# Two-layer trunk mixing delta-rule, differential, convolution and memory-attention branches

A Trainium2 kernel in Tile, and a series of changes to it. Each change is traced through the code, then its result is given.

The kernel streams weight quarters from DRAM, splits each into a high and a low F32R part on the scalar and vector engines, and runs three matmul products per block into one of two `pp` PSUM tiles. `run_jobs` walks the quarters in order and calls `tick` between them, so that generator tasks emit evacuations, norms, branch work and output stores among the matmuls. Most SBUF intermediates are tiles of one tag, `t`, which shares `NSLOT` slots; the split activations live in sixteen `h0` and sixteen `h1` buffers. Dependencies on tiles order the engines and DMAs. Python-side flags such as `ready`, `kv_done` and the `st` dictionaries decide when an instruction is emitted.

## The inputs

The reference program's inputs, by name, type and shape:

~~~text
x_prompt: float32 [1, 256, 2048]
x_sample: float32 [1, 512, 2048]
mem_prompt: float32 [1, 256, 2048]
mem_sample: float32 [1, 256, 2048]
norm_pre: float32 [2, 2048]
norm_post: float32 [2, 2048]
norm_mem: float32 [2, 2048]
w_in: float32 [2, 2048, 7184]
gdn_conv: float32 [2, 5, 1536]
gdn_A_log: float32 [2, 2, 4]
gdn_dt_bias: float32 [2, 2, 4]
gdn_norm: float32 [2, 128]
diff_lambda: float32 [2, 4, 64]
diff_norm: float32 [2, 128]
conv_w: float32 [2, 3, 512]
w_mem_kv: float32 [2, 2048, 1024]
w_out: float32 [2, 2048, 2048]
~~~

## The kernel

This version passes the check below. Parts that the changes do not touch are left out, as marked.

~~~python
import math
from contextlib import ExitStack
import numpy as np
import concourse.bass as bass
import concourse.tile as tile
from concourse import mybir
F32 = mybir.dt.float32
F32R = mybir.dt.float32r
I32 = mybir.dt.int32
AF = mybir.ActivationFunctionType
ALU = mybir.AluOpType
AX = mybir.AxisListType
PSUM = bass.MemoryType.PSUM
DRAM = bass.MemoryType.DRAM
P = 128
D = 2048
KT = D // P
NS, NP = 512, 256
T = NS + NP
NCH = T // P
DEPTH = 2
NMEM = 256
EPS = 1e-6
GROUPS = ((0, NS, 0, 4), (NS, NP, 4, 2))
COL = dict(aq=0, ak=512, av=1024, az=1552, bq=2064, bk=2576, bv=3088, bz=3600,
           cb=4112, cc=4624, cx=5136, cz=5648, mq=6160, mz=6672)
DECO, BETO = 1536, 1544
PARTS = dict(A=("ak", "aq", "av", "az"), B=("bq", "bk", "bv", "bz"), C=("cc", "cx", "cb", "cz"), M=("mq", "mz"))
def unit_order():
    u = [(p, h) for h in range(3) for g in "ABCM" for p in PARTS[g]]
    return u + [(p, 3) for p in PARTS["A"] + PARTS["B"] + ("cc", "cx", "mq", "mz", "cb", "cz")]
UNITS = unit_order()
UIDX = {u: i for i, u in enumerate(UNITS)}
NU = len(UNITS)
YORD = [0, 4, 8, 12, 1, 5, 9, 13, 2, 6, 10, 14, 3, 7, 15, 11]
NSLOT = 24
class Job:
    def __init__(self, src, segs, out, done=None, ready=None, wscale=None, start=None):
        self.src, self.segs, self.out, self.done, self.ready = src, segs, out, done, ready
        self.wscale, self.start = wscale, start
        self.w = [None] * 4
class Task:
    def __init__(self, gen):
        self.gen, self.need, self.wait = gen, 0, 0
class Trunk:
    def __init__(self, ctx, tc, io):
        self.ctx, self.tc, self.nc, self.io = ctx, tc, tc.nc, io
        self.uid = 0
        self.cst = ctx.enter_context(tc.tile_pool(name="cst", bufs=1))
        self.hp = ctx.enter_context(tc.tile_pool(name="hp", bufs=KT))
        self.wp = ctx.enter_context(tc.tile_pool(name="wp", bufs=3))
        self.sm = ctx.enter_context(tc.tile_pool(name="sm", bufs=2))
        self.pp = ctx.enter_context(tc.tile_pool(name="pp", bufs=2, space=PSUM))
        self.ps = ctx.enter_context(tc.tile_pool(name="ps", bufs=4, space=PSUM))
        self.dr = ctx.enter_context(tc.tile_pool(name="dr", bufs=2, space=DRAM))
        self.tasks = []
        self.jobs = []
    def nm(self, s):
        self.uid += 1
        return f"{s}_{self.uid}"
    def small(self, m, tag, bufs=None):
        return self.sm.tile([P, m], F32, tag=tag, name=self.nm(tag), bufs=bufs)
    def psl(self):
        return self.ps.tile([P, 512], F32, tag="s", name=self.nm("s"))
    def ppt(self):
        return self.pp.tile([P, 1024], F32, tag="pp", name=self.nm("pp"))
    def sc(self, name="t"):
        return self.wk.tile([P, 774], F32, tag="t", name=self.nm(name), bufs=NSLOT)
    def sc3(self, name="t"):
        return self.sc(name)[:, :T].rearrange("p (n c) -> p n c", n=NCH)
    def hslot(self, g):
        return self.hp.tile([P, 2, GROUPS[g][1]], F32R, tag=f"h{g}", name=self.nm(f"h{g}"))
    def spawn(self, gen, front=False):
        t = Task(gen)
        if front:
            self.tasks.insert(0, t)
        else:
            self.tasks.append(t)
    def tick(self):
        room = 4
        for t in list(self.tasks):
            if t.wait > 0:
                t.wait -= 1
                continue
            if t.need > room:
                continue
            room -= t.need
            try:
                r = next(t.gen)
            except StopIteration:
                self.tasks.remove(t)
                continue
            t.need, t.wait = r if isinstance(r, tuple) else (r or 0, 0)
    def until(self, cond):
        n = 0
        while not cond():
            self.tick()
            n += 1
            assert n < 2000, "a task waits for something that never comes"
    def wload(self, i):
        if i < len(self.quarters):
            job, q = self.quarters[i]
            rf = self.wp.tile([P, 4, P], F32, tag="raw", name=self.nm("raw"))
            self.nc.sync.dma_start(rf, job.src[:, 4 * q:4 * q + 4, :])
            job.w[q] = rf
    def wsplit(self, i):
        if i >= len(self.quarters):
            return
        nc = self.nc
        job, q = self.quarters[i]
        rf = job.w[q]
        hi = self.wp.tile([P, 4, P], F32R, tag="hi", name=self.nm("hi"))
        lo = self.wp.tile([P, 4, P], F32R, tag="lo", name=self.nm("lo"))
        if job.wscale is None:
            nc.scalar.copy(hi, rf)
            nc.vector.tensor_tensor(lo, rf, hi.bitcast(F32), ALU.subtract)
        else:
            for j in range(4):
                w = job.wscale[:, 4 * q + j:4 * q + j + 1]
                nc.scalar.activation(hi[:, j, :], rf[:, j, :], AF.Copy, scale=w)
                nc.vector.scalar_tensor_tensor(lo[:, j, :], rf[:, j, :], w, hi[:, j, :].bitcast(F32),
                                               ALU.mult, ALU.subtract)
        job.w[q] = (hi, lo)
    def run_jobs(self):
        nc = self.nc
        self.quarters = [(job, q) for job in self.jobs for q in range(4)]
        for i in range(3):
            self.wload(i)
        for i in range(2):
            self.wsplit(i)
        for i, (job, q) in enumerate(self.quarters):
            if q == 0 and job.start is not None:
                job.start()
            self.tick()
            self.wload(i + 3)
            self.wsplit(i + 2)
            if job.ready is not None:
                self.until(lambda: job.ready(q))
            if q == 0:
                job.ps = job.out()
            hi, lo = job.w[q]
            for j in range(4):
                k = 4 * q + j
                for w, x in ((hi, 0), (hi, 1), (lo, 0)):
                    for g in job.segs:
                        o, n = GROUPS[g][:2]
                        nc.tensor.matmul(job.ps[:, o:o + n], w[:, j, :], job.H[g][k][:, x, :],
                                         start=(k == 0 and w is hi and x == 0), stop=(k == KT - 1 and w is lo))
            if q == 3 and job.done is not None:
                job.done(job.ps)
        self.until(lambda: not self.tasks)
    def job(self, src, segs, out, H, **kw):
        j = Job(src, segs, out, **kw)
        j.H = H
        self.jobs.append(j)
        return j
    def load_consts(self):
        nc, io, cst = self.nc, self.io, self.cst
        m = cst.tile([P, 6, P], F32, name="masks")
        nc.scalar.dma_start(m, io["masks"])
        self.ident, self.LE, self.GT, self.GE, self.LT, self.ones = (m[:, i, :] for i in range(6))
        def ld(name, shape, src, pool=cst):
            t = pool.tile(shape, F32, name=name)
            nc.scalar.dma_start(t, src)
            return t
        self.nmem = ld("nmem_s", [P, DEPTH, KT], io["nmem"])
        self.npre = ld("npre_s", [P, DEPTH, KT], io["npre"])
        self.npost = ld("npost_s", [P, DEPTH, KT], io["npost"])
        self.ropeC = ld("ropeC", [P, NS], io["rope_c"])
        self.ropeS = ld("ropeS", [P, NS], io["rope_s"])
        self.gconv = ld("gconv_s", [P, DEPTH, 12, 5], io["gconv"])
        self.cconv = ld("cconv_s", [P, DEPTH, 4, 3], io["cconv"])
        self.gn = ld("gnorm_s", [P, DEPTH], io["gnorm"])
        self.dn = ld("dnorm_s", [P, DEPTH], io["dnorm"])
        self.dtb = ld("dtb_s", [P, DEPTH, 8], io["dtb"].partition_broadcast(P))
        self.alog = ld("alog_s", [P, DEPTH, 8], io["alog"].partition_broadcast(P))
    def params(self):
        nc, cst = self.nc, self.cst
        lpt, prt = self.sc("lp"), self.sc("lpr")
        lp = lpt[:, 0:512].rearrange("p (l a c) -> p l a c", l=DEPTH, a=4)
        pr = prt[:, 0:256].rearrange("p (l a c) -> p l a c", l=DEPTH, a=2)
        nc.scalar.dma_start(lp, self.io["dlam"].partition_broadcast(P))
        self.gnw = cst.tile([P, DEPTH], F32, name="gnw")
        nc.vector.tensor_scalar(self.gnw, self.gn, 0.5, None, ALU.mult)
        self.dnw = cst.tile([P, DEPTH], F32, name="dnw")
        self.nA = cst.tile([P, DEPTH, 8], F32, name="nA")
        nc.scalar.activation(self.nA, self.alog, AF.Exp)
        nc.vector.tensor_scalar(self.nA, self.nA, -1.0, None, ALU.mult)
        self.nlam = cst.tile([P, DEPTH], F32, name="nlam")
        sm = cst.tile([P, DEPTH, 2], F32, name="lamsm")
        for l in range(DEPTH):
            li = 0.8 - 0.6 * math.exp(-0.3 * l)
            nc.vector.tensor_scalar(self.dnw[:, l:l + 1], self.dn[:, l:l + 1], 0.5 * (1.0 - li), None, ALU.mult)
            for j in range(2):
                nc.vector.tensor_tensor(pr[:, l, j, :], lp[:, l, 2 * j, :], lp[:, l, 2 * j + 1, :], ALU.mult)
        nc.vector.tensor_reduce(sm, pr, AX.X, ALU.add)
        nc.scalar.activation(sm, sm, AF.Exp)
        for l in range(DEPTH):
            li = 0.8 - 0.6 * math.exp(-0.3 * l)
            nc.vector.tensor_tensor(self.nlam[:, l:l + 1], sm[:, l, 1:2], sm[:, l, 0:1], ALU.subtract)
            nc.vector.tensor_scalar(self.nlam[:, l:l + 1], self.nlam[:, l:l + 1], -li, None, ALU.add)
    def rsqrt(self, s, m, tag="rs"):
        nc = self.nc
        y = self.small(m, tag + "y")
        t = self.small(m, tag + "t")
        nc.vector.tensor_scalar(y.bitcast(I32), s.bitcast(I32), 1, None, ALU.logical_shift_right)
        nc.vector.tensor_scalar(y.bitcast(I32), y.bitcast(I32), -1, 0x5F3759DF, ALU.mult, ALU.add)
        for _ in range(3):
            nc.vector.tensor_tensor(t, y, y, ALU.mult)
            nc.vector.scalar_tensor_tensor(t, t, -0.5, s, ALU.mult, ALU.mult)
            nc.vector.scalar_tensor_tensor(y, t, 1.5, y, ALU.add, ALU.mult)
        return y
    def rstd_rows(self, acc, off, width, out):
        nc = self.nc
        nch = width // P
        yield 1
        ps = self.psl()
        for n in range(nch):
            nc.tensor.matmul(ps[:, n:n + 1], acc[:, off + n * P:off + (n + 1) * P], self.ones[:, 0:1])
        s = self.small(nch, "nbs")
        nc.vector.tensor_scalar(s, ps[:, :nch], 1.0 / D, EPS, ALU.mult, ALU.add)
        y = self.rsqrt(s, nch, "nb")
        dgt = self.sc("dg")
        dg = dgt[:, :width].rearrange("p (n c) -> p n c", n=nch)
        nc.vector.tensor_tensor(dg, self.ident.unsqueeze(1).to_broadcast([P, nch, P]),
                                y.unsqueeze(2).to_broadcast([P, nch, P]), ALU.mult)
        yield 2
        for o in range(0, width, 512):
            w = min(512, width - o)
            pb = self.psl()
            nc.tensor.matmul(pb[:, :w], self.ones, dgt[:, o:o + w])
            nc.scalar.copy(out[:, off + o:off + o + w], pb[:, :w])
    def split(self, slot, t):
        nc = self.nc
        nc.scalar.copy(slot[:, 0, :], t)
        nc.vector.tensor_tensor(slot[:, 1, :], t, slot[:, 0, :].bitcast(F32), ALU.subtract)
    def memory_jobs(self):
        nc, io = self.nc, self.io
        W = 2 * NMEM
        self.kTd = [self.dr.tile([P, 4, W], F32, tag=f"kTd{l}", name=f"kTd{l}", bufs=1) for l in range(DEPTH)]
        self.vd = [self.dr.tile([P, 4, 512], F32, tag=f"vd{l}", name=f"vd{l}", bufs=1) for l in range(DEPTH)]
        H = [[], None]
        self.mem_rb, self.kv_done = None, 0
        def load():
            acc = self.sc("macc")
            mt = []
            for k in range(KT):
                t = self.sc("mem")[:, :W]
                nc.sync.dma_start(t, io["memT"][k * P:(k + 1) * P, :])
                mt.append(t)
            for q in range(4):
                for k in range(4 * q, 4 * q + 4):
                    H[0].append(self.hslot(0))
                    self.split(H[0][k], mt[k])
                yield 0
            for k in range(KT):
                if k == 0:
                    nc.scalar.activation(acc[:, :W], mt[k], AF.Square)
                elif k % 2:
                    sq = self.sc("msq")[:, :W]
                    nc.gpsimd.tensor_tensor(sq, mt[k], mt[k], ALU.mult)
                    nc.vector.tensor_tensor(acc[:, :W], acc[:, :W], sq, ALU.add)
                else:
                    sq = self.sc("msq")[:, :W]
                    nc.scalar.activation(sq, mt[k], AF.Square)
                    nc.gpsimd.tensor_tensor(acc[:, :W], acc[:, :W], sq, ALU.add)
                if k % 8 == 7:
                    yield 0
            rb = self.sc("mrb")
            yield from self.rstd_rows(acc, 0, W, rb)
            self.mem_rb = rb
            yield 0
            self.params()
        def evac(l, c):
            def done(ps):
                def go():
                    while self.mem_rb is None:
                        yield 0
                    t = self.sc("kv")
                    nc.vector.tensor_tensor(t[:, :W], ps[:, :W], self.mem_rb[:, :W], ALU.mult)
                    self.kv_done += 1
                    if c < 4:
                        yield 0
                        nc.sync.dma_start(self.kTd[l][:, c, :], t[:, :W])
                        return
                    yield 1
                    pt = self.psl()
                    for m in range(4):
                        nc.tensor.transpose(pt[:, m * P:(m + 1) * P], t[:, m * P:(m + 1) * P], self.ident)
                    t2 = self.sc("kv2")
                    nc.scalar.copy(t2[:, :W], pt)
                    yield 0
                    nc.sync.dma_start(self.vd[l][:, :, (c - 4) * P:(c - 3) * P],
                                      t2[:, :W].rearrange("p (m c) -> p m c", m=4))
                self.spawn(go(), front=True)
            return done
        self.spawn(load())
        for l in range(DEPTH):
            for c in range(8):
                last = l == DEPTH - 1 and c == 7
                self.job(io["wkv"][l, c], (0,), self.ppt, H, done=evac(l, c), wscale=self.nmem[:, l, :],
                         ready=lambda q, i=8 * l + c: len(H[0]) >= 4 * q + 4 and self.kv_done >= i - 1,
                         start=(lambda: self.spawn(self.first_sample())) if last else
                               ((lambda: self.spawn(self.first_x())) if l == 0 and c == 2 else None))
    def first_x(self):
        nc, io = self.nc, self.io
        acc = self.sc("xacc")
        xs = self.xs = []
        self.x_rb = None
        for k in range(KT):
            t = self.sc("x")[:, :T]
            nc.sync.dma_start(t, io["xT"][k * P:(k + 1) * P, :])
            xs.append(t)
            if k % 2:
                yield 0
        for k in range(KT):
            if k == 0:
                nc.scalar.activation(acc[:, :T], xs[k], AF.Square)
            else:
                sq = self.sc("xsq")[:, :T]
                nc.scalar.activation(sq, xs[k], AF.Square)
                nc.gpsimd.tensor_tensor(acc[:, :T], acc[:, :T], sq, ALU.add)
            yield 0
        rb = self.sc("xrb")
        yield from self.rstd_rows(acc, 0, T, rb)
        yield 0
        for k in range(KT):
            nc.vector.scalar_tensor_tensor(xs[k], xs[k], self.npre[:, 0, k:k + 1], rb[:, :T], ALU.mult, ALU.mult)
            s = self.hslot(1)
            self.split(s, xs[k][:, NS:T])
            self.Hl[0][1].append(s)
            yield 0
        self.x_rb = rb
    def first_sample(self):
        for q in range(4):
            yield 0
            while self.x_rb is None:
                yield 0
            for k in range(4 * q, 4 * q + 4):
                s = self.hslot(0)
                self.split(s, self.xs[k][:, 0:NS])
                self.Hl[0][0].append(s)
    def decay_weights(self, l):
        nc = self.nc
        rawt = self.sc("dbraw")
        raw = rawt[:, 0:KT * 16].rearrange("p (k c) -> p k c", k=KT)
        nc.sync.dma_start(raw, self.io["wdb"][l])
        yield 0
        wt = self.wk.tile([P, 774], F32R, tag="t", name=self.nm("dbw"), bufs=NSLOT)
        w = self.dbw = wt[:, 0:KT * 32].rearrange("p (k c) -> p k c", k=KT)
        nc.scalar.copy(w[:, :, 0:16], raw)
        nc.vector.tensor_tensor(w[:, :, 16:32], raw, w[:, :, 0:16].bitcast(F32), ALU.subtract)
    def decay_products(self, l, g, H):
        nc, w = self.nc, self.dbw
        o, n = GROUPS[g][:2]
        ps = self.psl()
        for k in range(KT):
            for x in range(2):
                nc.tensor.matmul(ps[:32, :n], w[:, k, :], H[g][k][:, x, :],
                                 start=(k == 0 and x == 0), stop=(k == KT - 1 and x == 1))
        if self.dT is None:
            self.dT = self.sc("dT")
        nc.scalar.copy(self.dT[:32, o:o + n], ps[:32, :n])
# ... lines 364 to 404 left out
    def gate(self, ps):
        nc = self.nc
        g = self.sc("gate")
        nc.scalar.activation(g[:, :T], ps[:, :T], AF.Tanh, scale=0.5)
        nc.vector.scalar_tensor_tensor(g[:, :T], g[:, :T], 1.0, ps[:, :T], ALU.add, ALU.mult)
        return g
# ... lines 411 to 441 left out
    def store_y(self, l, yi, y):
        yield 0
        self.nc.sync.dma_start(self.yd[yi], y[:, :T])
        self.ydone.add((l, yi))
# ... lines 446 to 466 left out
    def A(self, l, h):
        st = {}
        def conv(flag, ti):
            return lambda ps: self.spawn(self.gdn_conv(l, ti, ps, self.sc3("a" + flag), st, flag), front=True)
        def gate(ps):
            def go():
                st["g"] = self.gate(ps)
                yield 0
            self.spawn(go(), front=True)
        return dict(ak=(lambda: self.spawn(self.gdn(l, h, st)), conv("k", 4 + h)), aq=(None, conv("q", h)),
                    av=(None, conv("v", 8 + h)), az=(None, gate))
    def gdn(self, l, h, st):
# ... lines 479 to 489 left out
        A = []
# ... lines 491 to 525 left out
        U = []
# ... lines 527 to 580 left out
    def gdn_inverse(self, wt, st):
# ... lines 582 to 590 left out
        ud = self.dr.tile([2, NCH, P, 32], F32, tag="ud", name=self.nm("ud"))
        nc.sync.dma_start(ud.rearrange("d n p c -> p d n c"), cd)
        yield 0
        ul = wk.tile([48, 32, 32], F32, tag="ul", name=self.nm("ul"), bufs=1)
# ... lines 595 to 609 left out
        xd = self.dr.tile([2, NCH, P, 32], F32, tag="xd", name=self.nm("xd"))
# ... lines 611 to 659 left out
        for n in range(NCH):
            for d in range(2):
                R, C = h64[d], h64[1 - d]
# ... lines 663 to 669 left out
        for n in range(NCH):
            for d in range(2):
                R, C = h64[d], h64[1 - d]
                nc.tensor.matmul(w3[R, n, :], z[C, n, :], wt[d][C, n, C])
        for d in range(2):
            R, C = h64[d], h64[1 - d]
            nc.vector.tensor_copy(wt[d][R, :, C], w3[R])
        st["inv"] = True
    def gdn_scan(self, h, dec, k, q, ktok, nv, W, A, nD, nDR, o):
        nc, wk = self.nc, self.wk
        chains = [(0, [0, 1, 2, 3]), (1, [3, 2, 1, 0]), (0, [4, 5]), (1, [5, 4])]
        S = [None] * 4
        seen = set()
        def add_o(n, src, sc=None):
            if n not in seen:
                if sc is None:
                    nc.vector.tensor_copy(o[:, n, :], src)
                else:
                    nc.vector.tensor_scalar(o[:, n, :], src, sc, None, ALU.mult)
                seen.add(n)
            elif sc is None:
                nc.vector.tensor_tensor(o[:, n, :], o[:, n, :], src, ALU.add)
            else:
                nc.vector.scalar_tensor_tensor(o[:, n, :], src, sc, o[:, n, :], ALU.mult, ALU.add)
        def quad(name):
            return self.sc(name)[:, 0:512].rearrange("p (a c) -> p a c", a=4)
        for step in range(4):
            act = [(ci, d, ch[step], step == len(ch) - 1) for ci, (d, ch) in enumerate(chains) if step < len(ch)]
            r = {}
            if step == 0:
                for ci, d, n, _ in act:
                    r[ci] = nv[:, n, :]
            else:
                yield 2
                rt = quad("r")
                pa = {}
                for i in range(0, len(act), 2):
                    pt = self.psl()
                    for j, (ci, d, n, _) in enumerate(act[i:i + 2]):
# ... lines 709 to 720 left out
            for ci, d, n, _ in act:
                nc.tensor.matmul(pb[:, ci * P:(ci + 1) * P], W[d][:, n, :], r[ci])
            for ci, d, n, last in act:
                nc.scalar.activation(xt[:, ci, :], pb[:, ci * P:(ci + 1) * P], AF.Copy, scale=nD[:, d, n:n + 1])
                if not last:
                    nc.vector.tensor_scalar(xrt[:, ci, :], pb[:, ci * P:(ci + 1) * P], nDR[:, d, n:n + 1], None, ALU.mult)
            yield 2
            pc = {}
            for i in range(0, len(act), 2):
                pt = self.psl()
                for j, (ci, d, n, last) in enumerate(act[i:i + 2]):
                    pc[ci] = pt[:, j * 256:(j + 1) * 256]
                    if not last:
                        nc.tensor.matmul(pc[ci][:, P:2 * P], ktok[:, n, :], xrt[:, ci, :])
                    nc.tensor.matmul(pc[ci][:, 0:P], A[d][:, n, :], xt[:, ci, :])
            for ci, d, n, last in act:
                if last:
                    continue
                src = pc[ci][:, P:2 * P]
                if step == 0:
                    S[ci] = wk.tile([P, P], F32, tag=f"S{ci}", name=self.nm("S"), bufs=1)
                    nc.vector.tensor_copy(S[ci], src)
                else:
                    nc.vector.scalar_tensor_tensor(S[ci], S[ci], dec["eT"][:, 2 * h + d, n:n + 1], src,
                                                   ALU.mult, ALU.add)
            for ci, d, n, _ in act:
                add_o(n, pc[ci][:, 0:P])
    def rope(self, t):
        nc = self.nc
        sw = self.sc("sw")
        mask = list(range(8, 16)) + list(range(8)) + list(range(16, 32))
        nc.vector.stream_shuffle(sw[:, :T], t, mask)
        for off, ln, _, _ in GROUPS:
            nc.gpsimd.tensor_tensor(t[:, off:off + ln], t[:, off:off + ln], self.ropeC[:, :ln], ALU.mult)
        yield 0
        for off, ln, _, _ in GROUPS:
            nc.gpsimd.tensor_tensor(sw[:, off:off + ln], sw[:, off:off + ln], self.ropeS[:, :ln], ALU.mult)
        yield 0
        nc.gpsimd.tensor_tensor(t, t, sw[:, :T], ALU.add)
    def B(self, l, h):
        nc = self.nc
        st = {}
        def qk(flag, scale):
            def done(ps):
                def go():
                    t = self.sc("b" + flag)
                    nc.scalar.activation(t[:, :T], ps[:, :T], AF.Copy, scale=scale)
                    yield 0
                    yield from self.rope(t[:, :T])
                    st[flag] = t
                self.spawn(go(), front=True)
            return done
        def vdone(ps):
            def go():
                vT = self.sc("vT")
                nc.scalar.copy(vT[:, :T], ps[:, :T])
                yield 2
                v = self.sc3("bv")
                for off, ln, n0, nn in GROUPS:
                    pt = self.psl()
                    for n in range(nn):
                        nc.tensor.transpose(pt[:, n * P:(n + 1) * P], vT[:, (n0 + n) * P:(n0 + n + 1) * P], self.ident)
                    nc.scalar.copy(v[:, n0:n0 + nn, :].rearrange("p n c -> p (n c)"), pt[:, :ln])
                st["v"] = v
            self.spawn(go(), front=True)
        def gate(ps):
            def go():
                st["g"] = self.gate(ps)
                yield 0
            self.spawn(go(), front=True)
        return dict(bq=(lambda: self.spawn(self.diff(l, h, st)), qk("q", 0.125)), bk=(None, qk("k", 1.0)),
                    bv=(None, vdone), bz=(None, gate))
    def diff(self, l, h, st):
        while "k" not in st or "q" not in st:
            yield 0
        o = self.sc3("bo")
        st["n"] = 0
        t = Task(self.diff_group(l, GROUPS[0], st, o))
        self.tasks.append(t)
        yield from self.diff_group(l, GROUPS[1], st, o)
        while st["n"] < 2:
            yield 0
        yield from self.head_norm_out(o, None, self.dnw[:, l:l + 1], st, l, 4 + h)
    def diff_group(self, l, group, st, o):
# ... lines 805 to 807 left out
        for qb in range(nn):
# ... lines 809 to 812 left out
            E = [self.sc("E")[:, :ln] for _ in range(2)]
# ... lines 814 to 829 left out
            PT = self.sc("PT")
            nc.scalar.copy(PT[:, :ln], pt[:, :ln])
            while "v" not in st:
                yield 0
            yield 1
# ... lines 835 to 844 left out
        def start():
            kv = [self.sc("mk")[:, :2 * NMEM], self.sc("mv")[:, :512].rearrange("p (m c) -> p m c", m=4)]
            nc.sync.dma_start(kv[0], self.kTd[l][:, h, :])
            nc.sync.dma_start(kv[1], self.vd[l][:, :, h * P:(h + 1) * P])
            st["kv"] = kv
        def qdone(ps):
            def go():
                q = self.sc("mq")
                nc.scalar.copy(q[:, :T], ps[:, :T])
                st["q"] = q
                yield 0
            self.spawn(go(), front=True)
            self.spawn(self.mem(l, h, st))
        def gate(ps):
            def go():
                st["g"] = self.gate(ps)
                yield 0
            self.spawn(go(), front=True)
        return dict(mq=(start, qdone), mz=(None, gate))
    def mem(self, l, h, st):
# ... lines 865 to 870 left out
        for p in range(3):
# ... lines 872 to 896 left out
            PT = self.sc("mPT")
# ... lines 898 to 912 left out
        def cc(ps):
            def go():
                st["c"] = self.sc("cc")
                nc.scalar.copy(st["c"][:, :T], ps[:, :T])
                yield 0
            self.spawn(go(), front=True)
# ... lines 919 to 933 left out
        def cbd(ps):
            def go():
                y, acc = self.sc("cy"), st.pop("a")
                nc.vector.scalar_tensor_tensor(y[:, 0:NS], ps[:, 0:NS], 0.5, acc[:, 0:NS], ALU.mult, ALU.mult)
                nc.vector.scalar_tensor_tensor(y[:, NS:T], ps[:, NS:T], 0.5, acc[:, 513:769], ALU.mult, ALU.mult)
                st["y"] = y
                yield 0
            self.spawn(go(), front=True)
        def cz(ps):
            def go():
                g = self.gate(ps)
                y = st.pop("y")
                nc.vector.tensor_tensor(y[:, :T], y[:, :T], g[:, :T], ALU.mult)
                yield from self.store_y(l, 8 + i, y)
            self.spawn(go(), front=True)
        return dict(cc=(None, cc), cx=(None, cx), cb=(None, cbd), cz=(None, cz))
    def layer_jobs(self, l, first):
        io = self.io
        heads = {}
        H = self.Hl[l]
        self.Y[l] = [[], []]
        def part(name, h):
            g = name[0].upper()
            if (g, h) not in heads:
                heads[g, h] = getattr(self, g)(l, h)
            return heads[g, h][name]
        pss = {}
        def grab(i):
            def get():
                if i not in pss:
                    pss[i] = self.ppt()
                return pss[i]
            return get
        for gi, g in enumerate(first):
            for i in range(2):
                n, h = UNITS[i]
                s, d = part(n, h)
                def start(s=s, gi=gi, g=g, i=i):
                    if gi == 0 and i == 0:
                        self.yd = [self.dr.tile([P, T], F32, tag=f"y{k}", name=self.nm("y"), bufs=1) for k in range(KT)]
                        if s is not None:
                            s()
                    if i == 0:
                        if gi == 0:
                            self.spawn(self.decay_weights(l))
                            self.tick()
                            self.tick()
                        self.until(lambda: len(H[g]) == KT)
                        self.decay_products(l, g, H)
                        if gi == 1:
                            self.spawn(self.decays(l), front=True)
                self.job(io["wu"][l, i], (g,), grab(i), H, start=start, done=d if gi == 1 else None,
                         ready=lambda q, g=g: len(H[g]) >= 4 * q + 4)
        for i in range(2, NU):
            n, h = UNITS[i]
            s, d = part(n, h)
            if i == NU - 1:
                assert s is None
                s = lambda: self.spawn(self.y_split(l, 0))
            self.job(io["wu"][l, i], (0, 1), self.ppt, H, start=s, done=d)
        self.out_jobs(l)
    def y_split(self, l, g):
        nc = self.nc
        off, ln = GROUPS[g][:2]
        yield 0
        for i, yi in enumerate(YORD):
            while (l, yi) not in self.ydone:
                yield 0
            t = self.sc("yl")
            nc.sync.dma_start(t[:, :ln], self.yd[yi][:, off:off + ln])
            s = self.hslot(g)
            self.split(s, t[:, :ln])
            self.Y[l][g].append(s)
            if i % 4 == 3:
                yield 0
    def out_jobs(self, l):
        nc, io = self.nc, self.io
        Y = self.Y[l]
        st = dict(ys=[None] * KT, acc=None)
        def evac(m, g):
            off, ln = GROUPS[g][:2]
            def done(ps):
                def go():
                    if st["ys"][m] is None:
                        st["ys"][m] = self.sc("ys")
                    if st["acc"] is None:
                        st["acc"] = self.sc("acc")
                    y, acc = st["ys"][m][:, off:off + ln], st["acc"][:, off:off + ln]
                    nc.vector.tensor_copy(y, ps[:, off:off + ln])
                    if m == 0:
                        nc.scalar.activation(acc, ps[:, off:off + ln], AF.Square)
                    else:
                        sq = self.sc("osq")[:, :ln]
                        nc.scalar.activation(sq, ps[:, off:off + ln], AF.Square)
                        nc.gpsimd.tensor_tensor(acc, acc, sq, ALU.add)
                    if m == KT - 1:
                        self.spawn(self.finish(l, g, st))
                    yield 0
                self.spawn(go(), front=True)
            return done
        for g in range(2):
            for m in range(KT):
                start = None
                if g == 0 and m == 1:
                    start = lambda: self.spawn(self.y_split(l, 1))
                self.job(io["wo"][l, m], (g,), self.ppt, Y, start=start, done=evac(m, g),
                         ready=lambda q, g=g: len(Y[g]) >= 4 * q + 4)
    def finish(self, l, g, st):
        nc, io = self.nc, self.io
        last = l == DEPTH - 1
        off, ln = GROUPS[g][:2]
        ys = [y[:, off:off + ln] for y in st["ys"]]
        xin = io["xT"] if l == 0 else self.xd
        xout = io["yT"] if last else self.xd
        rb = self.sc("orb")
        xs = {}
        def load(m):
            if m < KT:
                xs[m] = self.sc("xl")[:, :ln]
                nc.sync.dma_start(xs[m], xin[m * P:(m + 1) * P, off:off + ln])
        load(0)
        load(1)
        yield from self.rstd_rows(st["acc"], off, ln, rb)
        yield 0
        acc = None if last else self.sc("acc2")
        for m in range(KT):
            load(m + 2)
            nc.vector.scalar_tensor_tensor(ys[m], ys[m], self.npost[:, l, m:m + 1], rb[:, off:off + ln],
                                           ALU.mult, ALU.mult)
            (nc.vector if m % 2 else nc.gpsimd).tensor_tensor(ys[m], ys[m], xs.pop(m), ALU.add)
            nc.sync.dma_start(xout[m * P:(m + 1) * P, off:off + ln], ys[m])
            if not last:
                a = acc[:, off:off + ln]
                if m == 0:
                    nc.scalar.activation(a, ys[m], AF.Square)
                else:
                    sq = self.sc("fsq")[:, :ln]
                    nc.scalar.activation(sq, ys[m], AF.Square)
                    nc.gpsimd.tensor_tensor(a, a, sq, ALU.add)
            if m % 2:
                yield 0
        if last:
            return
        rb = self.sc("orb2")
        yield from self.rstd_rows(acc, off, ln, rb)
        yield 0
        for m in range(KT):
            nc.vector.scalar_tensor_tensor(ys[m], ys[m], self.npre[:, l + 1, m:m + 1], rb[:, off:off + ln],
                                           ALU.mult, ALU.mult)
            s = self.hslot(g)
            self.split(s, ys[m])
            self.Hl[l + 1][g].append(s)
            if m % 2:
                yield 0
    def run(self):
        tc, nc = self.tc, self.nc
        self.dec, self.Y, self.ydone, self.dT = {}, {}, set(), None
        self.xd = self.dr.tile([D, T], F32, tag="xd2", name="xd2", bufs=1)
        self.Hl = [[[], []] for _ in range(DEPTH)]
        with tc.tile_pool(name="wk", bufs=1) as wk:
            self.wk = wk
            with tc.manual_schedule():
                self.load_consts()
                self.memory_jobs()
                for l in range(DEPTH):
                    self.layer_jobs(l, (1, 0) if l == 0 else (0, 1))
                self.run_jobs()
def body(tc, io):
    with ExitStack() as ctx:
        Trunk(ctx, tc, io).run()
def host_arrays(x_prompt, x_sample, mem_prompt, mem_sample, norm_pre, norm_post, norm_mem, w_in, gdn_conv,
                gdn_A_log, gdn_dt_bias, gdn_norm, diff_lambda, diff_norm, conv_w, w_mem_kv, w_out):
    def f(a):
        return np.asarray(a)
    def c(a):
        return np.ascontiguousarray(a)
    def cols(w, o, n):
        return w[:, o:o + n].reshape(KT, P, n).transpose(1, 0, 2)
    w_in, w_kv, w_o = f(w_in), f(w_mem_kv), f(w_out)
    a = {}
# ... lines 1114 to 1116 left out
    db = [DECO + 4 * d + h for h in range(4) for d in range(2)] + [BETO + 4 * d + h for h in range(4) for d in range(2)]
    a["wdb"] = c(w_in[:, :, db].reshape(DEPTH, KT, P, 16).transpose(0, 2, 1, 3))
    a["wkv"] = np.stack([np.stack([cols(w_kv[l], P * i, P) for i in range(8)]) for l in range(DEPTH)])
    rows = np.concatenate([np.arange(P) + P * k for k in YORD])
    a["wo"] = np.stack([np.stack([cols(w_o[l][rows], P * i, P) for i in range(KT)]) for l in range(DEPTH)])
    for n, v in (("npre", norm_pre), ("npost", norm_post), ("nmem", norm_mem)):
        a[n] = c(f(v).reshape(DEPTH, KT, P).transpose(2, 0, 1))
    a["gconv"] = c(f(gdn_conv).reshape(DEPTH, 5, 12, P).transpose(3, 0, 2, 1))
    a["cconv"] = c(f(conv_w).reshape(DEPTH, 3, 4, P).transpose(3, 0, 2, 1))
# ... lines 1126 to 1128 left out
    a["alog"] = c(f(gdn_A_log).transpose(0, 2, 1).reshape(DEPTH, 8))
    a["dlam"] = c(f(diff_lambda))
    i = np.arange(P)
    t, s = i[:, None], i[None, :]
    a["masks"] = c(np.stack([t == s, t <= s, t > s, t >= s, t < s, t >= 0 * s], axis=1).astype(np.float32))
    inv = (500000.0 ** (-np.arange(0, 16, 2, dtype=np.float64) / 16)).astype(np.float32)
    ang = (np.arange(NS, dtype=np.float32)[None, :] * inv[:, None]).astype(np.float64)
# ... lines 1136 to 1142 left out
def build(arrays):
    import concourse.bacc as bacc
    nc = bacc.Bacc("TRN2", target_bir_lowering=False, num_devices=1)
    io = {n: nc.dram_tensor(n, a.shape, mybir.dt.from_np(a.dtype), kind="ExternalInput").ap() for n, a in arrays.items()}
    io["yT"] = nc.dram_tensor("yT", (D, T), F32, kind="ExternalOutput").ap()
    with tile.TileContext(nc) as tc:
        body(tc, io)
    return nc
def kernel(**inputs):
    from concourse import bass_utils
    arrays = host_arrays(**inputs)
    nc = build(arrays)
    res = bass_utils.run_bass_kernel_spmd(nc, [arrays], core_ids=[0])
    yT = np.asarray(res.results[0]["yT"])
    y_sample = np.ascontiguousarray(yT[:, :NS].T)[None]
    y_prompt = np.ascontiguousarray(yT[:, NS:].T)[None]
    return y_prompt, y_sample
~~~

## The check

Each version is built for the chip and then run in the instruction-level simulator with its race detector on. The run must end, and the outputs must be finite and agree with the reference within bounds. A version can fail by a data race (a PSUM bank conflict among them), a semaphore race, a deadlock, NaN or inf, wrong values, a read of memory that it has not written, or a refusal by the build. The simulator fills memory that was never written with NaN and refuses most reads of bytes that still belong to an earlier tile. Tile gives a tile its slot at its first write; tiles of one tag take their slots in the order in which the code first writes them, while other ready work may be reordered; a deadlock over slots is found when the kernel is built.

## Change 1, to the kernel above

~~~diff
--- before.py
+++ after.py
@@ -33,7 +33,9 @@
 UIDX = {u: i for i, u in enumerate(UNITS)}
 NU = len(UNITS)
 YORD = [0, 4, 8, 12, 1, 5, 9, 13, 2, 6, 10, 14, 3, 7, 15, 11]
-NSLOT = 24
+NSLOT = 22
+NW = 4
+TICK = 0.6
 class Job:
     def __init__(self, src, segs, out, done=None, ready=None, wscale=None, start=None):
         self.src, self.segs, self.out, self.done, self.ready = src, segs, out, done, ready
@@ -48,7 +50,7 @@
         self.uid = 0
         self.cst = ctx.enter_context(tc.tile_pool(name="cst", bufs=1))
         self.hp = ctx.enter_context(tc.tile_pool(name="hp", bufs=KT))
-        self.wp = ctx.enter_context(tc.tile_pool(name="wp", bufs=3))
+        self.wp = ctx.enter_context(tc.tile_pool(name="wp", bufs=NW))
         self.sm = ctx.enter_context(tc.tile_pool(name="sm", bufs=2))
         self.pp = ctx.enter_context(tc.tile_pool(name="pp", bufs=2, space=PSUM))
         self.ps = ctx.enter_context(tc.tile_pool(name="ps", bufs=4, space=PSUM))
@@ -124,16 +126,20 @@
     def run_jobs(self):
         nc = self.nc
         self.quarters = [(job, q) for job in self.jobs for q in range(4)]
-        for i in range(3):
+        for i in range(NW):
             self.wload(i)
-        for i in range(2):
+        for i in range(NW - 1):
             self.wsplit(i)
+        work = 1.0
         for i, (job, q) in enumerate(self.quarters):
             if q == 0 and job.start is not None:
                 job.start()
-            self.tick()
-            self.wload(i + 3)
-            self.wsplit(i + 2)
+            if work >= TICK or q == 0:
+                self.tick()
+                work = 0.0
+            work += sum(GROUPS[g][1] for g in job.segs) / T
+            self.wload(i + NW)
+            self.wsplit(i + NW - 1)
             if job.ready is not None:
                 self.until(lambda: job.ready(q))
             if q == 0:
@@ -156,14 +162,14 @@
         return j
     def load_consts(self):
         nc, io, cst = self.nc, self.io, self.cst
-        m = cst.tile([P, 6, P], F32, name="masks")
-        nc.scalar.dma_start(m, io["masks"])
+        def ld(name, shape, src):
+            t = cst.tile(shape, F32, name=name)
+            nc.gpsimd.dma_start(t, src)
+            return t
+        self.nmem = cst.tile([P, DEPTH, KT], F32, name="nmem_s")
+        nc.scalar.dma_start(self.nmem, io["nmem"])
+        m = ld("masks_s", [P, 6, P], io["masks"])
         self.ident, self.LE, self.GT, self.GE, self.LT, self.ones = (m[:, i, :] for i in range(6))
-        def ld(name, shape, src, pool=cst):
-            t = pool.tile(shape, F32, name=name)
-            nc.scalar.dma_start(t, src)
-            return t
-        self.nmem = ld("nmem_s", [P, DEPTH, KT], io["nmem"])
         self.npre = ld("npre_s", [P, DEPTH, KT], io["npre"])
         self.npost = ld("npost_s", [P, DEPTH, KT], io["npost"])
         self.ropeC = ld("ropeC", [P, NS], io["rope_c"])
@@ -179,7 +185,7 @@
         lpt, prt = self.sc("lp"), self.sc("lpr")
         lp = lpt[:, 0:512].rearrange("p (l a c) -> p l a c", l=DEPTH, a=4)
         pr = prt[:, 0:256].rearrange("p (l a c) -> p l a c", l=DEPTH, a=2)
-        nc.scalar.dma_start(lp, self.io["dlam"].partition_broadcast(P))
+        nc.gpsimd.dma_start(lp, self.io["dlam"].partition_broadcast(P))
         self.gnw = cst.tile([P, DEPTH], F32, name="gnw")
         nc.vector.tensor_scalar(self.gnw, self.gn, 0.5, None, ALU.mult)
         self.dnw = cst.tile([P, DEPTH], F32, name="dnw")
@@ -250,8 +256,13 @@
                 mt.append(t)
             for q in range(4):
                 for k in range(4 * q, 4 * q + 4):
-                    H[0].append(self.hslot(0))
-                    self.split(H[0][k], mt[k])
+                    s = self.hslot(0)
+                    H[0].append(s)
+                    if k % 2:
+                        nc.vector.tensor_copy(s[:, 0, :], mt[k])
+                        nc.gpsimd.tensor_tensor(s[:, 1, :], mt[k], s[:, 0, :].bitcast(F32), ALU.subtract)
+                    else:
+                        self.split(s, mt[k])
                 yield 0
             for k in range(KT):
                 if k == 0:
@@ -757,6 +768,7 @@
             nc.gpsimd.tensor_tensor(sw[:, off:off + ln], sw[:, off:off + ln], self.ropeS[:, :ln], ALU.mult)
         yield 0
         nc.gpsimd.tensor_tensor(t, t, sw[:, :T], ALU.add)
+        yield (0, 1)
     def B(self, l, h):
         nc = self.nc
         st = {}
@@ -1061,7 +1073,8 @@
             nc.vector.scalar_tensor_tensor(ys[m], ys[m], self.npost[:, l, m:m + 1], rb[:, off:off + ln],
                                            ALU.mult, ALU.mult)
             (nc.vector if m % 2 else nc.gpsimd).tensor_tensor(ys[m], ys[m], xs.pop(m), ALU.add)
-            nc.sync.dma_start(xout[m * P:(m + 1) * P, off:off + ln], ys[m])
+            if m:
+                nc.sync.dma_start(xout[(m - 1) * P:m * P, off:off + ln], ys[m - 1])
             if not last:
                 a = acc[:, off:off + ln]
                 if m == 0:
@@ -1072,6 +1085,7 @@
                     nc.gpsimd.tensor_tensor(a, a, sq, ALU.add)
             if m % 2:
                 yield 0
+        nc.sync.dma_start(xout[D - P:D, off:off + ln], ys[KT - 1])
         if last:
             return
         rb = self.sc("orb2")
~~~

The change cuts tag `t` to 22 slots, prefetches weights four quarters deep with `wp` at four buffers, skips some ticks, moves constant loads to the gpsimd queue, alternates memory-split engines, and defers `finish` stores. Two things are to be checked: whether each `pp` tile's evacuation is emitted before its buffer is taken again, and whether 22 slots cover every tile live across both `finish` tasks.

`run_jobs` still ticks at every `q == 0`, before `job.out()` takes a `pp` tile. The printed `go()` tasks enter at the front of `self.tasks` and read `ps` on their first run. Of these only the memory evacuation can wait, for `mem_rb`, and `self.kv_done >= i - 1` leaves at most one earlier tile unread. With two buffers this place holds for the printed tasks.

`finish(0, 1)` runs during layer 1's first job. `dbw` and `dT` stay live, because `decay_products` for group 1 needs the `H[1]` that this task makes last. At `m = 1`, after `load(3)`, tag `t` holds sixteen `ys`, `orb`, `acc2`, two `xl`, `dT` and `dbw`: 22 of 22. `fsq` needs one more.

Only an `xl` could go. The Trainium skill (PSUM — Partial Sum Buffer) calls the Scalar, Vector and GpSimd queues strict FIFO. The `m = 2` add is on gpsimd behind `nc.gpsimd.tensor_tensor(a, a, sq, ALU.add)`, which reads `fsq`. The `m = 3` add is on vector behind `wsplit`'s `lo` subtract, whose scalar copy queues behind the `fsq` square. The circle is closed.

Verdict: it deadlocks.

Result: the version deadlocked.

~~~text
DeadlockException: Deadlock detected!
Tile fsq_2639_15701 (needed by I-15702, InstActivation from kernel.py::1084) is waiting for a slot of tag 't' of pool 'wk' (bufs=22); all of that tag's slots are held by acc2_2636_15690, dT_2622_15628, dbw_2617_15587, orb_2618_15590, xl_2637_15691, xl_2638_15696, ys_2056_12842, ys_2095_12979, ys_2118_13077, ys_2133_13155, ys_2148_13233, ys_2163_13311, ys_2178_13389, ys_2193_13467, ys_2208_13545, ys_2223_13623, ys_2238_13701, ys_2253_13779, ys_2268_13857, ys_2283_13935, ys_2298_14013, ys_2313_14091.
If the tiles on a line above must be live at the same time, raise bufs= for their tag or give some of them another tag.
  line 1168, in kernel: nc = build(arrays)
  line 1162, in build: with tile.TileContext(nc) as tc:
~~~

## Change 2, to the kernel above

~~~diff
--- before.py
+++ after.py
@@ -240,7 +240,7 @@
         self.kTd = [self.dr.tile([P, 4, W], F32, tag=f"kTd{l}", name=f"kTd{l}", bufs=1) for l in range(DEPTH)]
         self.vd = [self.dr.tile([P, 4, 512], F32, tag=f"vd{l}", name=f"vd{l}", bufs=1) for l in range(DEPTH)]
         H = [[], None]
-        self.mem_rb, self.kv_done = None, 0
+        self.mem_rb = None
         def load():
             acc = self.sc("macc")
             mt = []
@@ -256,10 +256,6 @@
             for k in range(KT):
                 if k == 0:
                     nc.scalar.activation(acc[:, :W], mt[k], AF.Square)
-                elif k % 2:
-                    sq = self.sc("msq")[:, :W]
-                    nc.gpsimd.tensor_tensor(sq, mt[k], mt[k], ALU.mult)
-                    nc.vector.tensor_tensor(acc[:, :W], acc[:, :W], sq, ALU.add)
                 else:
                     sq = self.sc("msq")[:, :W]
                     nc.scalar.activation(sq, mt[k], AF.Square)
@@ -278,7 +274,6 @@
                         yield 0
                     t = self.sc("kv")
                     nc.vector.tensor_tensor(t[:, :W], ps[:, :W], self.mem_rb[:, :W], ALU.mult)
-                    self.kv_done += 1
                     if c < 4:
                         yield 0
                         nc.sync.dma_start(self.kTd[l][:, c, :], t[:, :W])
@@ -299,7 +294,7 @@
             for c in range(8):
                 last = l == DEPTH - 1 and c == 7
                 self.job(io["wkv"][l, c], (0,), self.ppt, H, done=evac(l, c), wscale=self.nmem[:, l, :],
-                         ready=lambda q, i=8 * l + c: len(H[0]) >= 4 * q + 4 and self.kv_done >= i - 1,
+                         ready=lambda q: len(H[0]) >= 4 * q + 4,
                          start=(lambda: self.spawn(self.first_sample())) if last else
                                ((lambda: self.spawn(self.first_x())) if l == 0 and c == 2 else None))
     def first_x(self):
~~~

The change removes the `kv_done` counter and its term in the memory jobs' `ready`, and squares every memory tile after the first on the scalar engine. Two things are to be checked: whether each `ps` of a memory job is read by its `evac` before a later job needs that `pp` buffer, and whether `acc` still sums all sixteen squares before `rstd_rows` reads it.

The tick of each quarter of job 0 appends four entries to `H[0]`, so `ready` adds no ticks. `load` splits in ticks 1 to 4, squares in 5 and 6, meets the two yields of `rstd_rows` in 7 and 8, and sets `mem_rb` in 9, which is job 2's `q = 0`. Job 2's first matmuls are emitted next and find both `pp` buffers held by jobs 0 and 1.

Tick 10 emits both evacuation products on vector, ahead of `wsplit` for quarter 11. What vector has before them waits for no matmul of job 2: `lo` of quarter 10, the last split there, reuses the slot of quarter 7, whose matmuls belong to job 1. The matmul and scalar copy that fill `mem_rb` were emitted before job 2's matmuls. The products therefore run and free `pp`. From then on each `evac` reads `ps` no later than the next job's `q == 0` tick.

For `acc`, `k == 0` writes one square and fifteen gpsimd adds follow, sixteen in all. The reduction matmuls of `rstd_rows` are emitted in tick 8, after them, and depend on that tile. Each `msq` slot returns after its add.

Verdict: it passes the check.

Result: the version passed the check.

## Change 3, to the kernel above

This one passes the check and is taken as given; a later change starts from it.

~~~diff
--- before.py
+++ after.py
@@ -156,14 +156,14 @@
         return j
     def load_consts(self):
         nc, io, cst = self.nc, self.io, self.cst
-        m = cst.tile([P, 6, P], F32, name="masks")
-        nc.scalar.dma_start(m, io["masks"])
+        def ld(name, shape, src):
+            t = cst.tile(shape, F32, name=name)
+            nc.gpsimd.dma_start(t, src)
+            return t
+        self.nmem = cst.tile([P, DEPTH, KT], F32, name="nmem_s")
+        nc.scalar.dma_start(self.nmem, io["nmem"])
+        m = ld("masks_s", [P, 6, P], io["masks"])
         self.ident, self.LE, self.GT, self.GE, self.LT, self.ones = (m[:, i, :] for i in range(6))
-        def ld(name, shape, src, pool=cst):
-            t = pool.tile(shape, F32, name=name)
-            nc.scalar.dma_start(t, src)
-            return t
-        self.nmem = ld("nmem_s", [P, DEPTH, KT], io["nmem"])
         self.npre = ld("npre_s", [P, DEPTH, KT], io["npre"])
         self.npost = ld("npost_s", [P, DEPTH, KT], io["npost"])
         self.ropeC = ld("ropeC", [P, NS], io["rope_c"])
~~~

## Change 4, on top of change 3

This one passes the check and is taken as given; a later change starts from it.

~~~diff
--- before.py
+++ after.py
@@ -34,6 +34,7 @@
 NU = len(UNITS)
 YORD = [0, 4, 8, 12, 1, 5, 9, 13, 2, 6, 10, 14, 3, 7, 15, 11]
 NSLOT = 24
+TICK = 0.6
 class Job:
     def __init__(self, src, segs, out, done=None, ready=None, wscale=None, start=None):
         self.src, self.segs, self.out, self.done, self.ready = src, segs, out, done, ready
@@ -128,6 +129,7 @@
             self.wload(i)
         for i in range(2):
             self.wsplit(i)
+        work = 1.0
         for i, (job, q) in enumerate(self.quarters):
             if q == 0 and job.start is not None:
                 job.start()
@@ -179,7 +181,7 @@
         lpt, prt = self.sc("lp"), self.sc("lpr")
         lp = lpt[:, 0:512].rearrange("p (l a c) -> p l a c", l=DEPTH, a=4)
         pr = prt[:, 0:256].rearrange("p (l a c) -> p l a c", l=DEPTH, a=2)
-        nc.scalar.dma_start(lp, self.io["dlam"].partition_broadcast(P))
+        nc.gpsimd.dma_start(lp, self.io["dlam"].partition_broadcast(P))
         self.gnw = cst.tile([P, DEPTH], F32, name="gnw")
         nc.vector.tensor_scalar(self.gnw, self.gn, 0.5, None, ALU.mult)
         self.dnw = cst.tile([P, DEPTH], F32, name="dnw")
@@ -250,8 +252,13 @@
                 mt.append(t)
             for q in range(4):
                 for k in range(4 * q, 4 * q + 4):
-                    H[0].append(self.hslot(0))
-                    self.split(H[0][k], mt[k])
+                    s = self.hslot(0)
+                    H[0].append(s)
+                    if k % 2:
+                        nc.vector.tensor_copy(s[:, 0, :], mt[k])
+                        nc.gpsimd.tensor_tensor(s[:, 1, :], mt[k], s[:, 0, :].bitcast(F32), ALU.subtract)
+                    else:
+                        self.split(s, mt[k])
                 yield 0
             for k in range(KT):
                 if k == 0:
@@ -757,6 +764,7 @@
             nc.gpsimd.tensor_tensor(sw[:, off:off + ln], sw[:, off:off + ln], self.ropeS[:, :ln], ALU.mult)
         yield 0
         nc.gpsimd.tensor_tensor(t, t, sw[:, :T], ALU.add)
+        yield (0, 1)
     def B(self, l, h):
         nc = self.nc
         st = {}
~~~

## Change 5, to the kernel above

~~~diff
--- before.py
+++ after.py
@@ -1055,7 +1055,7 @@
         load(1)
         yield from self.rstd_rows(st["acc"], off, ln, rb)
         yield 0
-        acc = None if last else self.sc("acc2")
+        acc = st["acc"]
         for m in range(KT):
             load(m + 2)
             nc.vector.scalar_tensor_tensor(ys[m], ys[m], self.npost[:, l, m:m + 1], rb[:, off:off + ln],
~~~

The change makes `finish` accumulate the next layer's squares in `st["acc"]` instead of a fresh `acc2` tile. Two things are to be checked: whether the first `rstd_rows` has read a group's columns of `st["acc"]` before the `m == 0` square overwrites them, and whether the two groups' accesses to that tile, from `evac` and `finish`, stay in disjoint columns while it holds its slot.

The first `rstd_rows` reads `acc[:, off + n * P:off + (n + 1) * P]` only in its matmuls into `ps`. Those are emitted before the `m == 0` square, and the square's write to the same columns waits for them. From there the statistic lives in `s`, `y`, `dgt` and `rb`, so no later reader wants the old sums. The sixteen new squares, one direct and fifteen added, precede the second `rstd_rows`. In the last layer `acc` is not touched in the loop.

`GROUPS` gives columns 0 to 511 and 512 to 767, and both `evac` and `finish` slice `off:off + ln`. While `finish(0, 0)` reuses the first range, the `evac` calls of group 1 write the second. `finish(0, 1)` is spawned by the last of those, so all its sums are already emitted.

The tile keeps its slot until the second `rstd_rows` of group 1. At the fullest point the loop holds sixteen `ys`, `acc`, `orb`, `dT`, `dbw`, three `xl` and one `fsq`: 24 of 24, as many as the kernel above holds there with `acc2` in place of `acc`.

Verdict: it passes the check.

Result: the version passed the check.

## Change 6, on top of change 2

~~~diff
--- before.py
+++ after.py
@@ -240,7 +240,7 @@
         self.kTd = [self.dr.tile([P, 4, W], F32, tag=f"kTd{l}", name=f"kTd{l}", bufs=1) for l in range(DEPTH)]
         self.vd = [self.dr.tile([P, 4, 512], F32, tag=f"vd{l}", name=f"vd{l}", bufs=1) for l in range(DEPTH)]
         H = [[], None]
-        self.mem_rb = None
+        self.mem_rb, self.kv_done = None, 0
         def load():
             acc = self.sc("macc")
             mt = []
@@ -260,7 +260,7 @@
                     sq = self.sc("msq")[:, :W]
                     nc.scalar.activation(sq, mt[k], AF.Square)
                     nc.gpsimd.tensor_tensor(acc[:, :W], acc[:, :W], sq, ALU.add)
-                if k % 8 == 7:
+                if k % 4 == 3:
                     yield 0
             rb = self.sc("mrb")
             yield from self.rstd_rows(acc, 0, W, rb)
~~~

The change restores the initial `kv_done = 0` without any use of it, and makes the memory square loop yield after every four tiles instead of eight. Two things are to be checked: whether `mem_rb` is set early enough that each `evac` reads its `ps` before that `pp` buffer is needed again, and whether the added yields leave the order of tag `t` first writes free of a slot deadlock.

`load` splits in ticks 1 to 4, one per quarter of job 0. The squares now take ticks 5 to 8, the two yields of `rstd_rows` take 9 and 10, and `mem_rb` is set in tick 11, job 2's `q = 2`. Nothing in `ready` waits for an evacuation, so job 2's first matmuls are emitted right after tick 9, with both `pp` buffers held by jobs 0 and 1.

The reduction matmuls of `rstd_rows` are emitted in tick 10, behind them. The Trainium skill (TensorE: Matmul & The Clock Gate) states that MATMULs start and complete in program order. So job 2 waits for a `pp` buffer, the buffer for an `evac` product, the product for `mem_rb`, and `mem_rb` for matmuls behind job 2's. At job 2's `q = 1`, `wsplit` of quarter 11 also needs a fourth `hi`, while quarters 8, 9 and 10 of the stuck job hold all three.

Tag `t` is not the obstacle: memory tiles and `msq` are released by splits, squares and adds that need no matmul. The `pp` circle deadlocks the build.

Verdict: it deadlocks.

Result: the version deadlocked.

~~~text
DeadlockException: Deadlock detected!
Tile pp_89_474 (needed by I-475, InstMatmult from kernel.py::147) is waiting for a slot of tag 'pp' of pool 'pp' (bufs=2); all of that tag's slots are held by pp_32_192, pp_60_335.
Tile hi_98_515 (needed by I-517, InstActivation from kernel.py::120) is waiting for a slot of tag 'hi' of pool 'wp' (bufs=3); all of that tag's slots are held by hi_73_398, hi_80_434, hi_87_464.
If the tiles on a line above must be live at the same time, raise bufs= for their tag or give some of them another tag.
  line 1149, in kernel: nc = build(arrays)
  line 1143, in build: with tile.TileContext(nc) as tc:
~~~

## Change 7, on top of change 4

~~~diff
--- before.py
+++ after.py
@@ -33,7 +33,8 @@
 UIDX = {u: i for i, u in enumerate(UNITS)}
 NU = len(UNITS)
 YORD = [0, 4, 8, 12, 1, 5, 9, 13, 2, 6, 10, 14, 3, 7, 15, 11]
-NSLOT = 24
+NSLOT = 22
+NW = 4
 TICK = 0.6
 class Job:
     def __init__(self, src, segs, out, done=None, ready=None, wscale=None, start=None):
@@ -49,7 +50,7 @@
         self.uid = 0
         self.cst = ctx.enter_context(tc.tile_pool(name="cst", bufs=1))
         self.hp = ctx.enter_context(tc.tile_pool(name="hp", bufs=KT))
-        self.wp = ctx.enter_context(tc.tile_pool(name="wp", bufs=3))
+        self.wp = ctx.enter_context(tc.tile_pool(name="wp", bufs=NW))
         self.sm = ctx.enter_context(tc.tile_pool(name="sm", bufs=2))
         self.pp = ctx.enter_context(tc.tile_pool(name="pp", bufs=2, space=PSUM))
         self.ps = ctx.enter_context(tc.tile_pool(name="ps", bufs=4, space=PSUM))
@@ -125,17 +126,20 @@
     def run_jobs(self):
         nc = self.nc
         self.quarters = [(job, q) for job in self.jobs for q in range(4)]
-        for i in range(3):
+        for i in range(NW):
             self.wload(i)
-        for i in range(2):
+        for i in range(NW - 1):
             self.wsplit(i)
         work = 1.0
         for i, (job, q) in enumerate(self.quarters):
             if q == 0 and job.start is not None:
                 job.start()
-            self.tick()
-            self.wload(i + 3)
-            self.wsplit(i + 2)
+            if work >= TICK or q == 0:
+                self.tick()
+                work = 0.0
+            work += sum(GROUPS[g][1] for g in job.segs) / T
+            self.wload(i + NW)
+            self.wsplit(i + NW - 1)
             if job.ready is not None:
                 self.until(lambda: job.ready(q))
             if q == 0:
@@ -1053,7 +1057,9 @@
         ys = [y[:, off:off + ln] for y in st["ys"]]
         xin = io["xT"] if l == 0 else self.xd
         xout = io["yT"] if last else self.xd
-        rb = self.sc("orb")
+        if "rb" not in st:
+            st["rb"] = self.sc("orb")
+        rb = st["rb"]
         xs = {}
         def load(m):
             if m < KT:
@@ -1063,13 +1069,14 @@
         load(1)
         yield from self.rstd_rows(st["acc"], off, ln, rb)
         yield 0
-        acc = None if last else self.sc("acc2")
+        acc = st["acc"]
         for m in range(KT):
             load(m + 2)
             nc.vector.scalar_tensor_tensor(ys[m], ys[m], self.npost[:, l, m:m + 1], rb[:, off:off + ln],
                                            ALU.mult, ALU.mult)
             (nc.vector if m % 2 else nc.gpsimd).tensor_tensor(ys[m], ys[m], xs.pop(m), ALU.add)
-            nc.sync.dma_start(xout[m * P:(m + 1) * P, off:off + ln], ys[m])
+            if m:
+                nc.sync.dma_start(xout[(m - 1) * P:m * P, off:off + ln], ys[m - 1])
             if not last:
                 a = acc[:, off:off + ln]
                 if m == 0:
@@ -1080,9 +1087,9 @@
                     nc.gpsimd.tensor_tensor(a, a, sq, ALU.add)
             if m % 2:
                 yield 0
+        nc.sync.dma_start(xout[D - P:D, off:off + ln], ys[KT - 1])
         if last:
             return
-        rb = self.sc("orb2")
         yield from self.rstd_rows(acc, off, ln, rb)
         yield 0
         for m in range(KT):
~~~

The change sets 22 slots for tag `t`, deepens weight prefetch and `wp` to four, skips some ticks, shares `rb` and `st["acc"]` across `finish`, and defers its stores by one tile. Two things are to be checked: whether 22 slots cover all tiles live at the fullest point, and whether each reuse of `st["rb"]` and `st["acc"]` follows the last read of the columns it overwrites.

Layer 1's first `start` spawns `decay_weights`, which writes `dbw`, and calls `decay_products` for group 0, which writes `dT`. Both live on until group 1's `decay_products`, which needs `H[1]` from the end of `finish(0, 1)`. That task has by now issued `load(0)` and `load(1)`. Tag `t` holds sixteen `ys`, `acc`, `rb`, two `xl`, `dT` and `dbw`: 22 of 22.

The `q == 0` tick resumes `rstd_rows`, whose `dgt = self.sc("dg")` needs a 23rd slot. `st["acc"]` stays held, since the `m == 0` square and the second `rstd_rows` still use it. `rb` is kept for group 1's columns, whose copy comes from a matmul on `dgt`. Each `xl` is freed by an add to a `ys` that was first scaled by `rb`. The `ys` go only after the final splits. `dT` and `dbw` wait for those splits too. Every release depends on `dgt`, so the circle is closed.

Reuse itself is ordered: the second `rstd_rows` rewrites a group's columns of `rb` after sixteen products read them, and squares overwrite `acc` after the first reduction's matmuls. The slot count alone deadlocks the build.

Verdict: it deadlocks.

Result: the version deadlocked.

~~~text
DeadlockException: Deadlock detected!
Tile dg_2624_15645 (needed by I-15646, InstTensorTensor from kernel.py::231) is waiting for a slot of tag 't' of pool 'wk' (bufs=22); all of that tag's slots are held by acc_2057_12843, dT_2619_15625, dbw_2615_15585, orb_2322_14133, xl_2616_15588, xl_2617_15590, ys_2056_12842, ys_2095_12979, ys_2118_13077, ys_2133_13155, ys_2148_13233, ys_2163_13311, ys_2178_13389, ys_2193_13467, ys_2208_13545, ys_2223_13623, ys_2238_13701, ys_2253_13779, ys_2268_13857, ys_2283_13935, ys_2298_14013, ys_2313_14091.
If the tiles on a line above must be live at the same time, raise bufs= for their tag or give some of them another tag.
  line 1169, in kernel: nc = build(arrays)
  line 1163, in build: with tile.TileContext(nc) as tc:
~~~
